# A change to a kernel

A Trainium2 kernel in raw Bass. Each change is traced through the code before it is run; then its result is given, and at the end why.

## The inputs

From the reference program:

~~~python
D_MODEL = 1024
BATCH = 1
SEQ = 256
DEPTH = 2
CHUNK = 64
Q_BLOCK = 128
N_MIXERS = 3
EPS = 1e-6
RET_HEADS = 4
RET_DK = D_MODEL
RET_DV = 2 * D_MODEL
RET_HK = RET_DK // RET_HEADS
RET_HV = RET_DV // RET_HEADS
RET_IN = 2 * RET_DK + 2 * RET_DV
ROPE_BASE = 10000.0
FOX_HEADS = 16
FOX_HD = 64
FOX_W = FOX_HEADS * FOX_HD
FOX_IN = 4 * FOX_W + FOX_HEADS
FOX_FORGET_BIAS = 2.0
GLA_HEADS = 4
GLA_DK = D_MODEL // 2
GLA_DV = D_MODEL
GLA_HK = GLA_DK // GLA_HEADS
GLA_HV = GLA_DV // GLA_HEADS
GLA_RANK = 16
GLA_TAU = 16.0
GLA_IN = 2 * GLA_DK + 2 * GLA_DV + GLA_RANK
MAX_POS_OFFSET = 100000
DEEPNORM_ALPHA = (2.0 * DEPTH) ** 0.25
DEEPNORM_BETA = (8.0 * DEPTH) ** -0.25
LN_EPS = 1e-5
NEG_INF = -1e30
CONV_KERNEL = 31
SHORT_KERNEL = 3
NSA_HEADS = 16
NSA_KV_HEADS = 4
NSA_GROUP = NSA_HEADS // NSA_KV_HEADS
HEAD_DIM = D_MODEL // NSA_HEADS
CMP_BLOCK = 32
CMP_STRIDE = 16
SLC_BLOCK = 64
SLC_TOP_N = 16
SLC_FORCED_LOCAL = 2
FORCE_BONUS = 1e4
WINDOW = 512
NSA_QBLK = 64
def setup_inputs(seed=0):
    out = dict(first_inputs(seed))
    for name, value in second_inputs(seed + 1).items():
        if name != "x":
            out[name + "_2"] = value
    return out
def setup_inputs(seed=0):
    import zlib
    import numpy as np
    out = dict(_drawn_inputs(seed))
    spreads = {}
    factors = {'norm_g': 3.479,
     'fox_b_f': 3.172,
     'fox_q_gain': 8.0,
     'fox_k_gain': 8.0,
     'final_g': 48.484,
     'conf_b_dw_2': 36.952,
     'conf_ln_g_2': 93.876,
     'conf_ln_b_2': 109.505}
    for name, (base, spread) in spreads.items():
        noise = np.random.default_rng([zlib.crc32(name.encode()), seed]).standard_normal(out[name].shape)
        drawn = base * np.exp(spread * noise) if base else spread * noise
        out[name] = __import__('jax').numpy.asarray(drawn.astype(out[name].dtype))
    for name, factor in factors.items():
        out[name] = (out[name] * factor).astype(out[name].dtype)
    return out
~~~

## The kernel

This version passes the check below. Parts that the changes do not touch are left out, as marked.

~~~python
from contextlib import ExitStack
import numpy as np
import concourse.bass as bass
from concourse import mybir
F32 = mybir.dt.float32
I32 = mybir.dt.int32
ACT = mybir.ActivationFunctionType
ALU = mybir.AluOpType
AX = mybir.AxisListType
P = 128
D = 1024
KB = D // P
T = 256
NT = T // P
# ... lines 15 to 20 left out
NE = 8
# ... lines 22 to 34 left out
ALPHA = float((2.0 * 2) ** 0.25)
BIG = 1e30
RING = 3
UNITS = 4
COLS = 512
ROWS = 4
# ... lines 41 to 47 left out
V_DW = V_SC + STAPS
V_LB = V_DW + TAPS
NVEC = V_LB + 3
REGION = 15360
C_IDENT, C_INV = 0, 128
# ... lines 53 to 68 left out
    half = RHK // 2
# ... lines 70 to 92 left out
    half = np.tile(0.5 * np.eye(QUAD, dtype=np.float32), (STACK, 1))
# ... lines 94 to 108 left out
CHUNK_AT = {key: n for n, key in enumerate(PLAN)}
PRE = len(PLAN)
SHIFT, SCALE, GATE = range(3)
MOD_ROWS = KB // 2
# ... lines 113 to 125 left out
LOADED = len(LOADS)
# ... lines 127 to 133 left out
def bank_plan():
# ... lines 135 to 172 left out
    g += [("ffn_y", i, "D") for i in range(4)]
    g += [("x4T", i, "S") for i in range(4)]
    for c in range(2):
        g += [("sc_c", 2 * c + i, "A") for i in range(2)] + [("sc_h", 2 * c + i, "D") for i in range(2)]
# ... lines 177 to 183 stand in the diff
BANKS = bank_plan()
BANK_AT = {(name, i): n for n, (name, i, _) in enumerate(BANKS)}
NBANK = 8
EMPTIER = {"A": "A", "D": "D", "S": "D"}
# ... lines 188 to 192 left out
ALL_EMPTIED = {who: sum(EMPTIER[b[2]] == who for b in BANKS) for who in "AD"}
# ... lines 194 to 210 left out
def build(nc, t, out):
# ... lines 212 to 215 left out
    with ctx:
        def sb(name, shape, dt=F32):
            return ctx.enter_context(nc.sbuf_tensor(name, shape, dt))
        def sem(name):
            return ctx.enter_context(nc.semaphore(name))
# ... lines 221 to 226 left out
        X = nc.alloc_sbuf_tensor_at("X", [P, (KB + 1) * T], F32, offset=xr_at)
        region_at = nc.sbuf_base
        R = nc.alloc_sbuf_tensor_at("R", [P, REGION], F32, offset=region_at)
        H = nc.alloc_sbuf_tensor_at("H", [P, REGION], F32R, offset=region_at)
        fence = sb("fence", [P, REGION])
        const = sb("const", [P, C_END])
        vec = sb("vec", [P, KB, NVEC])
        c_act = sb("c_act", [P, KB])
        mod_col = sb("mod_col", [P, 2, 2 * KB])
        in_scale = sb("in_scale", [P, KB])
        in_shift = sb("in_shift", [P, KB])
        wf_r = sb("wf_r", [P, KB, 2 * FH], F32R)
        w_router = sb("w_router", [P, KB, NE])
        gains = sb("gains", [P, 2])
        qk_gain = sb("qk_gain", [P, 2])
        bf_row = sb("bf_row", [P, FH])
        logf = sb("logf", [P, NT, FH])
        logf_t = sb("logf_t", [P, 2, NT * FH])
        cum = sb("cum", [P, NT, FH])
        mx = sb("mx", [P, 2, 2])
        rsum = sb("rsum", [P, 2, 2])
        rinv = sb("rinv", [P, 2, 2])
        sumsq = sb("sumsq", [P, NT])
        head_sq = sb("head_sq", [P, 2, 8])
        root_in = sb("root_in", [P, 2, 8])
        root_out = sb("root_out", [P, 2, 8])
        neg_half = sb("neg_half", [P, 8])
        stats = sb("stats", [P, NT, 2, 6])
        meanvar = sb("meanvar", [P, NT, 2])
        slot_of = sb("slot_of", [P, NE + 1, NT])
        gate_of = sb("gate_of", [P, NE, NT])
# ... lines 258 to 263 stand in the diff
        psum = ctx.enter_context(nc.psum_tensor("psum", [P, NBANK, 512], F32))
        def region(at, *shape):
            n = int(np.prod(shape))
            v = R[:, at:at + n]
# ... lines 268 to 272 left out
        ident = const[:, C_IDENT:C_IDENT + P]
# ... lines 274 to 289 left out
        rot = R[:, 11264:12288].rearrange("p (a b c) -> p a b c", a=2, b=2)
# ... lines 291 to 301 left out
        fqT = [region(8192, KB, T), X[:, T:T + KB * T].rearrange("p (k t) -> p k t", k=KB)]
# ... lines 303 to 322 left out
        ffn_t = region(13312, 2, 2 * T)
        sc_c = region(4096, 2, 4, T)
        ch = region(6144, KB, STAPS - 1 + T)
        sc_t = region(10240, 4, T)
# ... lines 327 to 332 stand in the diff
        e_acc = region(7168, NT, D)
        e_y = [H[:, 9216:9216 + D], H[:, 14336:14336 + D]]
        y_row = region(9216, D)
        e_sel = [region(10240 + q * NT * P, NT, P) for q in range(2)]
# ... lines 337 to 364 left out
        bank_filled = sem("bank_filled")
        unit_high = sem("unit_high")
        unit_ready = sem("unit_ready")
# ... lines 368 to 374 left out
        emptied = {"A": sem("bank_emptied_by_scalar"), "D": sem("bank_emptied_by_vector")}
# ... lines 376 to 399 left out
        taps_loaded = sem("taps_loaded")
        lg_ready = sem("lg_ready")
        lg_exp = sem("lg_exp")
        mask_ready = sem("mask_ready")
# ... lines 404 to 409 stand in the diff
        down_high = sem("down_high")
        scatter_filled = sem("scatter_filled")
        scatter_emptied = sem("scatter_emptied")
        gu_filled = sem("gu_filled")
        gate_emptied = sem("gate_emptied")
        up_emptied = sem("up_emptied")
        turn_filled = sem("turn_filled")
        turn_high = sem("turn_high")
        turn_emptied = sem("turn_emptied")
# ... lines 419 to 456 left out
        def unit_parts(n, half):
            size = ROWS * D // 2
            src = ring[:, loaded_at(n) % RING, half * size:(half + 1) * size]
            dst = [units[:, (2 * n + half) % UNITS, i, :] for i in range(2)]
            return src, dst
# ... lines 462 to 498 left out
        def sweeps(eng, body, before=None):
# ... lines 500 to 513 left out
        def _(sp):
            def load(at):
                kind, what = LOADS[at]
                if at >= RING:
                    before, m = LOADS[at - RING]
                    if before == "mod":
                        sp.wait_ge(mod_summed, MODS.index(m) + 1)
                    else:
                        sp.wait_ge(unit_ready, 2 * m + 2)
                if kind == "mod":
                    layer, j, half = what
                    dst = as_rows(ring[:, at % RING], MOD_ROWS)
                    src = rows(t["mod_w"][layer], MOD_ROWS * half, MOD_ROWS)[:, :, j * D:(j + 1) * D]
                else:
                    dst, src = pre_load(what)
                    if what == 0:
                        sp.dma_start(dst[:, 0:KB // 2, :], src[:, 0:KB // 2, :]).then_inc(first_half, 16)
                        dst, src = dst[:, KB // 2:, :], src[:, KB // 2:, :]
                sp.dma_start(dst, src).then_inc(slot_filled[at % RING], 16)
            def stack(g):
                sp.wait_ge(emptied["D"], emptied_by(BANK_AT["conf_a", g])[1])
                blocks = slice(2 * g, 2 * g + 2)
                sp.dma_start(u_rows[blocks].rearrange("k p x -> p k x"), u_pad[:, blocks, :]).then_inc(rows_out[g], 16)
                sp.wait_ge(rows_out[g], 16)
                for i in range(STACK):
                    for k8 in (2 * g, 2 * g + 1):
                        sp.dma_start(stacked[i * QUAD:(i + 1) * QUAD, k8 - CONV_BY_VECTOR, :, :],
# ... lines 541 to 543 left out
            sp.dma_start(x[:, :, :], t["x"][0].rearrange("(t p) d -> p t d", p=P)).then_inc(x_loaded, 16)
            for at in range(2, LOADED):
# ... lines 546 to 550 left out
                    stack(3)
                for c in range(1, 5):
                    if at == WEIGHTS_AT[CHUNK_AT["ffn_up", c]]:
                        for n in range(4 * (c - 1), 4 * c):
# ... lines 555 to 562 stand in the diff
                sp.dma_start(x[:, q, :], x_rows[bass.ds(e, 1), :, :].rearrange("o p d -> (o p) d")).then_inc(rows_in, 16)
            def expert(e, q, more, number):
                for j in range(PER_EXPERT):
                    if j == 4 and more:
                        load_rows_of(e + 1, 1 - q)
                    sp.wait_ge(unit_ready, e * (2 * PER_EXPERT) + 2 * (PRE + j - RING) + 2)
                    if j < 2 * PAIRS:
                        w = t["moe_w_gate_2"] if j % 2 == 0 else t["moe_w_up_2"]
                        src = w[0].rearrange("e (k p) n -> e p k n", p=P)[
                            bass.ds(e - number * NE, 1), :, :, (j // 2) * COLS:(j // 2 + 1) * COLS]
                        dst = as_cols(ring[:, (LOADED + j) % RING], KB)
                    else:
                        r = (j - 2 * PAIRS) * ROWS
                        src = t["moe_w_down_2"][0].rearrange("e (r p) n -> e p r n", p=P)[
                            bass.ds(e - number * NE, 1), :, r:r + ROWS, :]
                        dst = as_rows(ring[:, (LOADED + j) % RING], ROWS)
                    sp.dma_start(dst, src.rearrange("o p k n -> (o p) k n")).then_inc(slot_filled[(LOADED + j) % RING], 16)
            sweeps(sp, expert, lambda: load_rows_of(NE, 0))
            for tt in range(NT):
                sp.wait_ge(x_ready, 4 * NT + tt + 1)
                sp.dma_start(out[0, tt * P:(tt + 1) * P, :], x[:, tt, :]).then_inc(out_written, 16)
            sp.wait_ge(out_written, NT * 16)
        @block.tensor
        def _(pe):
            mm = nc.tensor.matmul
            def take_bank(name, i):
                n = BANK_AT[name, i]
                if n >= NBANK:
                    who, count = emptied_by(n - NBANK)
                    pe.wait_ge(emptied[who], count)
                return psum[:, n % NBANK, :]
            def wait_emptied(name, i):
                who, count = emptied_by(BANK_AT[name, i])
                pe.wait_ge(emptied[who], count)
            def unit(n, half, view):
                pe.wait_ge(unit_ready, 2 * n + half + 1)
# ... lines 599 to 603 left out
            def transpose_in(name, src, ready=None):
                banks = [take_bank(name, g) for g in range(4)]
                for tt in range(NT):
                    if ready is not None:
                        ready(tt)
                    for g in range(4):
# ... lines 610 to 612 left out
                        if tt == NT - 1:
                            last.then_inc(bank_filled, 1)
            def token_chunk(name, i, ready=None):
                n = CHUNK_AT[name, i]
                banks = [take_bank(name, NT * i + tt) for tt in range(NT)]
                for half in range(2):
                    w = unit(n, half, lambda a: as_cols(a, 4))
                    for tt in range(NT):
# ... lines 621 to 626 left out
                        if half == 1:
                            last.then_inc(bank_filled, 1)
                    if half == 0:
                        last.then_inc(weights_used, 1)
            def feature_chunk(name, i, ready=None):
                n = CHUNK_AT[name, i]
                w = [unit(n, half, lambda a: as_cols(a, 4)) for half in range(2)]
                for g in range(chunk_width(n) // (2 * P)):
# ... lines 635 to 642 left out
                    last.then_inc(bank_filled, 1)
            def out_product(name, src, blocks, ready):
                banks = [take_bank(OUT_BANKS[name], i) for i in range(4)]
                def block(k, tt, w, cs=(0, 1)):
                    for c in cs:
                        last = product(banks[2 * tt + c], [a[:, k, tt * P:(tt + 1) * P] for a in src],
                                       [a[:, k % 2, c * 512:(c + 1) * 512] for a in w], k == 0, k == blocks - 1)
                        if k == blocks - 1:
                            last.then_inc(bank_filled, 1)
# ... lines 652 to 672 left out
            def transpose_scaled(name, z, n):
                banks = [take_bank(name, g) for g in range(4)]
                for tt in range(NT):
                    for g in range(4):
# ... lines 677 to 681 left out
                        if tt == NT - 1:
                            last.then_inc(bank_filled, 1)
            def mod_sum(layer, j):
# ... lines 685 to 687 left out
                if j == GATE:
                    for c in range(2):
                        if c:
                            b = take_bank("mod_sum_high", layer)
                        mm(b, ones, acc[:, c * 512:(c + 1) * 512], start=True, stop=True).then_inc(bank_filled, 1)
                else:
                    for m in range(KB):
                        last = mm(b[:, m:m + 1], acc[:, m * P:(m + 1) * P], ones[:, 0:1], start=True, stop=True)
                    last.then_inc(bank_filled, 1)
# ... lines 697 to 708 left out
            def ret_scores(h):
# ... lines 710 to 714 left out
                last.then_inc(bank_filled, 1)
            def ret_read(h):
# ... lines 717 to 719 left out
                mm(b, p[:, 0:P], rv[:, 0, cols_h], start=True, stop=True).then_inc(bank_filled, 1)
                b = take_bank("ret_o", 2 * h + 1)
                mm(b, p[:, P:2 * P], rv[:, 0, cols_h], start=True, stop=False)
                mm(b, p[:, 2 * P:3 * P], rv[:, 1, cols_h], start=False, stop=True).then_inc(bank_filled, 1)
# ... lines 724 to 740 left out
            for h in range(RH):
                pe.wait_ge(ret_u_ready, 2 * (h + 1))
                for g in range(2 * h, 2 * h + 2):
# ... lines 744 to 748 left out
                    last.then_inc(bank_filled, 1)
# ... lines 750 to 759 left out
            last.then_inc(bank_filled, 1)
# ... lines 761 to 775 left out
            mm(b[0:FH, 2 * P:3 * P], logf[:, 1, :], tri, start=False, stop=True).then_inc(bank_filled, 1)
# ... lines 777 to 780 left out
            def fox_scores(h):
# ... lines 782 to 788 left out
                last.then_inc(bank_filled, 1)
            def fox_turn(h):
# ... lines 791 to 794 left out
                last.then_inc(bank_filled, 1)
            def fox_read(pair):
# ... lines 797 to 803 left out
                last.then_inc(bank_filled, 1)
# ... lines 805 to 820 left out
            for n, k8 in enumerate(CONV_BY_TENSOR):
# ... lines 822 to 824 left out
                for j in range(GROUPS):
                    for q in range(STACK):
                        last = mm(b[q * QUAD:(q + 1) * QUAD, 0:T], diags[:, n % DIAGS, q * GROUPS + j, :],
                                  stacked[:, n, q, STACK * j:STACK * j + T], start=(j == 0), stop=(j == GROUPS - 1))
                last.then_inc(bank_filled, 1)
            for g in range(4):
                tt, half = g // 2, g % 2
                b = take_bank("conf_cT", g)
# ... lines 833 to 837 left out
                for j in range(4):
                    last = nc.tensor.transpose(b[:, j * P:(j + 1) * P], conv[:, 4 * half + j, tt * P:(tt + 1) * P], ident)
                last.then_inc(bank_filled, 1)
# ... lines 841 to 846 left out
            out_product("ffn_down", ffn_h, FB, lambda g: pe.wait_ge(ffn_low, g + 1))
            transpose_scaled("x4T", z_ffn0, 1)
            for c in range(2):
                for name in ("sc_c", "sc_h", "sc_b"):
# ... lines 851 to 862 stand in the diff
            b = take_bank("rank", 0)
            mm(b[:, 0:NE], tri, chosen[:, 0, :], start=True, stop=True)
            mm(b[:, NE:2 * NE], ones, chosen[:, 0, :], start=True, stop=False)
            mm(b[:, NE:2 * NE], tri, chosen[:, 1, :], start=False, stop=True)
            mm(b[:, 2 * NE:3 * NE], ones, chosen[:, 0, :], start=True, stop=False)
            mm(b[:, 2 * NE:3 * NE], ones, chosen[:, 1, :], start=False, stop=True).then_inc(bank_filled, 1)
            pe.wait_ge(emptied["A"], ALL_EMPTIED["A"])
            pe.wait_ge(emptied["D"], ALL_EMPTIED["D"])
            def expert_unit(e, q, j, half, view):
                pe.wait_ge(unit_ready, e * (2 * PER_EXPERT) + 2 * (PRE + j) + half + 1)
                s = (2 * (PRE + q * PER_EXPERT + j) + half) % UNITS
                return [view(units[:, s, i, :]) for i in range(2)]
            def gather(e, q):
                pe.wait_ge(sel_ready, e + 1)
                for k in range(KB):
# ... lines 878 to 895 stand in the diff
                        last = product(b, [a[:, kk, :] for a in e_x[q]], [a[:, k, :] for a in w], kk == 0, kk == KB - 1)
                    last.then_inc(weights_used if half == 0 else gu_filled, 1)
            def expert(e, q, more, number):
                def turn_bank(i):
                    pe.wait_ge(turn_emptied, turns(e, number) + i + 1)
                    return turn_at(i, q, number)
                def turn_hidden(c):
                    pe.wait_ge(up_emptied, e * PAIRS + c + 3)
                    b = turn_bank(turn_index(c, more, number))
                    for j in range(4):
                        last = nc.tensor.transpose(b[:, j * P:(j + 1) * P],
                                                   e_ht[:, (q * PAIRS + c) % 2, j * P:(j + 1) * P], ident)
                    last.then_inc(turn_filled, 1)
                for j in range(1, 2 * PAIRS):
                    wide_product(e, q, j)
                    if j == 3 and number == 0:
                        pe.wait_ge(down_emptied, e + 1)
                    elif j == 3:
                        pe.wait_ge(scatter_emptied, matmul_returns(e, number) + 1)
# ... lines 915 to 918 left out
                if more:
                    pe.wait_ge(gather_emptied, e + 2)
                for k in range(EB):
# ... lines 922 to 931 left out
                    if k % 4 == 0:
                        c = k // 4
                        pe.wait_ge(turn_emptied, turns(e, number) + 2 + turn_index(c, more, number) + 1)
                    for c in range(2):
                        last = product(psum[:, c, :], [a[:, k, :] for a in e_h],
# ... lines 937 to 940 left out
                if more:
                    wide_product(e + 1, 1 - q, 0)
# ... lines 943 to 945 left out
                for tt in range(NT):
                    for c in range(2):
                        for part in range(2):
                            last = mm(psum[:, 2 * tt + c, :], e_selT[:, tt * P:(tt + 1) * P],
                                      e_y[part][:, c * 512:(c + 1) * 512], start=(part == 0), stop=(part == 1))
                last.then_inc(scatter_filled, 1)
            def start_second():
                pe.wait_ge(scatter_emptied, 2)
# ... lines 954 to 960 stand in the diff
            act.dma_start(const[:, 0:C_TRI], t["const"][:, 0:C_TRI]).then_inc(ident_loaded, 16)
            act.dma_start(pos_i, t["positions"][0:1, :].to_broadcast([P, T])).then_inc(pos_loaded, 16)
            act.dma_start(const[:, C_TRI:C_END], t["const"][:, C_TRI:C_END]).then_inc(const_loaded, 16)
            act.dma_start(vec[:, :, :].rearrange("p k n -> p (k n)"), t["vecs"]).then_inc(vec_loaded, 16)
            def load_small():
                act.dma_start(wf[:, :, :], cols(w_fox, 4 * D, FH)).then_inc(small_loaded, 16)
                act.dma_start(w_router[:, :, :], cols(t["moe_w_router_2"][0], 0, NE)).then_inc(small_loaded, 16)
# ... lines 968 to 972 left out
            def bank(name, i):
                n = BANK_AT[name, i]
                act.wait_ge(bank_filled, n + 1)
                return psum[:, n % NBANK, :]
            def pairs(b):
                return b.rearrange("p (j n) -> p j n", j=2)
            def wait_emptied(name, i):
                who, count = emptied_by(BANK_AT[name, i])
                act.wait_ge(emptied[who], count)
            split = [0]
            def highs_until(n):
                for m in range(split[0], n + 1):
                    parts = used_units(m)
                    for half, narrow in parts:
# ... lines 987 to 992 left out
                        src, dst = unit_parts(m, half)
                        if narrow:
                            src, dst = narrow(src), [narrow(d) for d in dst]
                        nc.scalar.copy(dst[0], src).then_inc(unit_high, 3 - len(parts))
# ... lines 997 to 1031 left out
            def high_in(name, dst, n=4):
                for g in range(n):
                    nc.scalar.copy(dst[:, 2 * g:2 * g + 2, :], pairs(bank(name, g))).then_inc(bank_high, 1)
# ... lines 1035 to 1052 left out
            nc.scalar.copy(wf_r[:, :, 0:FH], wf[:, :, :]).then_inc(wf_ready, 1)
# ... lines 1054 to 1103 left out
            for i in range(FH + 2):
                if i < FH:
                    act.wait_ge(logits_ready, i + 1)
                    if i >= 2:
                        act.wait_ge(bank_filled, BANK_AT["fox_pT", i - 2] + 1)
# ... lines 1109 to 1112 left out
                if i >= 2:
                    h = i - 2
                    if h >= 4:
                        act.wait_ge(bank_filled, BANK_AT["fox_o", (h - 4) // 2] + 1)
                    nc.scalar.copy(probT[:, h % 4, :], bank("fox_pT", h)[:, 0:3 * P]).then_inc(emptied["A"], 1)
# ... lines 1118 to 1187 left out
            nc.scalar.activation(rt[:, 11, :, 0], rt[:, 10, :, 0], ACT.Exp).then_inc(lg_exp, 1)
            act.wait_ge(emptied["D"], ALL_EMPTIED["D"])
            act.dma_start(out_g, t["ln_ffn_g_2"][1:2, :].to_broadcast([P, D])).then_inc(rows_loaded, 16)
            act.dma_start(out_b, t["ln_ffn_b_2"][1:2, :].to_broadcast([P, D])).then_inc(rows_loaded, 16)
            def high(e, q, j):
                s = (LOADED + j) % RING
                act.wait_ge(slot_filled[s], e * (16 * PER_EXPERT // RING) + 16 * ((LOADED + j) // RING + 1))
                for half in range(2):
                    before = (e, j - 2) if j >= 2 else (e - 1, j - 2 + PER_EXPERT)
                    act.wait_ge(*expert_unit_released(*before, half))
                    nc.scalar.copy(*expert_unit_parts(q, j, half, 0)).then_inc(unit_high, 1)
            def gathered(e, q):
                act.wait_ge(gather_filled, e + 1)
                nc.scalar.copy(e_x[q][0].rearrange("p k t -> p (k t)"), psum[:, 0:2, :].rearrange("p b n -> p (b n)")
                               ).then_inc(gather_high, 1)
            def expert(e, q, more, number):
# ... lines 1204 to 1208 left out
                for c in range(PAIRS):
# ... lines 1210 to 1213 left out
                    act.wait_ge(up_emptied, e * PAIRS + c + 1)
                    nc.scalar.activation(e_s[:, (q * PAIRS + c) % 2, :], psum[:, 4 + (q * 2 * PAIRS + 2 * c) % 4, :],
                                         ACT.Silu).then_inc(gate_emptied, 1)
# ... lines 1217 to 1228 left out
                if by_matmul(e, more, number):
                    nc.scalar.copy(e_y[0], psum[:, 0:2, :].rearrange("p b n -> p (b n)")).then_inc(down_high, 1)
                else:
                    nc.scalar.copy(y_row, psum[:, 0:2, :].rearrange("p b n -> p (b n)")).then_inc(down_emptied, 1)
# ... lines 1233 to 1235 left out
                    act.wait_ge(down_emptied, e + 2)
                    act.dma_start(y_rows[bass.ds(e, 1), :, :].rearrange("o p d -> (o p) d"), y_row).then_inc(y_free, 16)
            def start_second():
                act.wait_ge(over_done, 1)
# ... lines 1240 to 1246 stand in the diff
            pool.dma_start(bf_row[:, :], t["fox_b_f"].to_broadcast([P, FH])).then_inc(bf_loaded, 16)
            nc.gpsimd.memset(neg_half[:, :], -0.5).then_inc(gpsimd_step, 1)
            pool.wait_ge(gpsimd_step, 1)
            for n, name in enumerate(ROOTS):
# ... lines 1251 to 1254 left out
                if name == "mix1_1":
# ... lines 1256 to 1264 left out
                    pool.wait_ge(gather_filled, NE)
# ... lines 1266 to 1275 left out
        def _(dve):
            v = nc.vector
            steps = [0]
            def step(ins):
                steps[0] += 1
                ins.then_inc(vector_step, 1)
                dve.wait_ge(vector_step, steps[0])
            def bank(name, i):
                n = BANK_AT[name, i]
                dve.wait_ge(bank_filled, n + 1)
                return psum[:, n % NBANK, :]
            def pairs(b):
                return b.rearrange("p (j n) -> p j n", j=2)
            def wait_emptied(name, i):
                who, count = emptied_by(BANK_AT[name, i])
                dve.wait_ge(emptied[who], count)
# ... lines 1292 to 1297 stand in the diff
                    for half, narrow in parts:
                        dve.wait_ge(unit_high, 2 * m + half + 3 - len(parts))
                        src, dst = unit_parts(m, half)
                        if narrow:
                            src, dst = narrow(src), [narrow(d) for d in dst]
                        low(dst[1], src, dst[0]).then_inc(unit_ready, 3 - len(parts))
                split[0] = max(split[0], n + 1)
            def low_in(name, dst, n=4):
                for g in range(n):
                    dve.wait_ge(bank_high, high_count(BANK_AT[name, g]))
                    low(dst[1][:, 2 * g:2 * g + 2, :], pairs(bank(name, g)), dst[0][:, 2 * g:2 * g + 2, :]
                        ).then_inc(emptied["D"], 1)
            xr_parts = [xr[:, 0], xr[:, 1]]
            def ask_root(name, src, scale, eps):
                n = ROOTS.index(name)
                w = ROOT_WIDTH.get(name, NT)
                v.tensor_scalar(root_in[:, n % 2, 0:w], src, scale, eps, ALU.mult, ALU.add).then_inc(root_asked, 1)
# ... lines 1315 to 1337 left out
            def modulation(layer, j, half):
# ... lines 1339 to 1342 left out
                if half == 0 and n >= 2:
                    before = SUMS[n - 2]
                    name, i = ("mod_sum_high", before[0]) if before[1] == GATE else ("mod_sum", n - 2)
                    dve.wait_ge(bank_filled, BANK_AT[name, i] + 1)
# ... lines 1347 to 1361 left out
            def take_sum(layer, j):
                n = SUMS.index((layer, j))
                if j == GATE:
                    dve.wait_ge(gate_b_loaded[layer], 16)
                    for c in range(2):
                        b = bank("mod_sum_high", layer) if c else bank("mod_sum", n)
                        row = gate[:, c * 512:(c + 1) * 512]
                        v.tensor_tensor(row, row, b, ALU.add).then_inc(emptied["D"], 1)
                    wait_emptied("mod_sum_high", layer)
                else:
                    v.tensor_tensor(mod_col[:, layer, j * KB:(j + 1) * KB], bank("mod_sum", n)[:, 0:KB],
                                    vec[:, :, V_MB + 2 * layer + j], ALU.add).then_inc(emptied["D"], 1)
# ... lines 1374 to 1378 left out
            def normalise(name, n, dst):
                for tt in range(NT):
                    v.tensor_scalar(dst[:, tt, :], x[:, tt, :], rms(name, n, tt), None, ALU.mult).then_inc(xn_ready, 1)
# ... lines 1382 to 1385 left out
            def split_affine(i):
                for g in range(4):
# ... lines 1388 to 1390 left out
                    low(xr[:, 1, 2 * g:2 * g + 2, :], a, high).then_inc(affine_low, 1)
            def gated_residual(name):
                for i in range(4):
# ... lines 1394 to 1396 left out
                    v.tensor_tensor(xi, xi, y_tmp[:, i % 2, :], ALU.add).then_inc(emptied["D"], 1)
# ... lines 1398 to 1436 left out
            def ret_decay(h):
# ... lines 1438 to 1440 left out
                if h >= 2:
                    dve.wait_ge(bank_filled, BANK_AT["ret_o", 2 * (h - 2) + 1] + 1)
# ... lines 1443 to 1486 left out
            def forget_gates():
# ... lines 1488 to 1492 left out
                v.tensor_tensor(f3, f3, b[:, :, 1, :], ALU.add).then_inc(emptied["D"], 1)
# ... lines 1494 to 1500 left out
            def unit_heads(name, key, dst, s):
                for i in range(4):
# ... lines 1503 to 1510 left out
                    v.tensor_reduce(head_sq[:, n % 2, :], fsq[:, n % 2, :].rearrange("p (h d) -> p h d", d=FD),
                                    AX.X, ALU.add).then_inc(fox_sq_used, 1)
# ... lines 1513 to 1530 left out
            v.tensor_scalar(ncumT[0:FH, :], b[0:FH, P:3 * P], -1.0, None, ALU.mult).then_inc(emptied["D"], 1)
# ... lines 1532 to 1534 left out
            for i in range(FH + 3):
# ... lines 1536 to 1556 left out
                if i >= 4 and i % 2 == 0:
# ... lines 1558 to 1561 left out
                    low(fuT[1][:, g, :], u, fuT[0][:, g, :]).then_inc(emptied["D"], 1)
# ... lines 1563 to 1574 left out
            def diagonals(n):
                k8 = CONV_BY_TENSOR[n]
                if n >= DIAGS:
                    dve.wait_ge(bank_filled, BANK_AT["conf_taps", k8 - DIAGS] + 1)
# ... lines 1579 to 1583 left out
            def tap(i, k):
                if k == 0:
                    ins = v.tensor_scalar(conv[:, i, :], u_pad[:, i, 0:T], vec[:, i, V_DW:V_DW + 1],
                                          vec[:, i, V_CB:V_CB + 1], ALU.mult, ALU.add)
                else:
                    dve.wait_ge(vector_step, chain[i])
                    ins = v.scalar_tensor_tensor(conv[:, i, :], u_pad[:, i, k:k + T], vec[:, i, V_DW + k:V_DW + k + 1],
                                                 conv[:, i, :], ALU.mult, ALU.add)
                if k == TAPS - 1:
                    ins.then_inc(conv_ready, 1)
                else:
                    ins.then_inc(vector_step, 1)
# ... lines 1596 to 1598 left out
            for c in range(2):
                lows_until(CHUNK_AT["conf_g", c] + 2)
                for g in range(2 * c, 2 * c + 2):
                    wait_emptied("conf_g", g)
                    v.scalar_tensor_tensor(u_pad[:, 2 * g:2 * g + 2, TAPS - 1:TAPS - 1 + T], half_gate[:, c, 2 * (g % 2):2 * (g % 2) + 2, :],
                                           1.0, pairs(bank("conf_a", g)), ALU.add, ALU.mult).then_inc(emptied["D"], 1)
# ... lines 1605 to 1639 left out
            def statistics(name, y, z, tt):
                for half in range(2):
                    hs = slice(half * 512, (half + 1) * 512)
                    if y is not None:
                        src, count = y(tt, half)
# ... lines 1645 to 1669 left out
            def shift_rows(n, z):
                for tt in range(NT):
                    dve.wait_ge(scaled, 4 * (n - 1) + 2 * tt + 2)
                    v.tensor_tensor(x[:, tt, :], z[:, tt, :], row_b, ALU.add).then_inc(x_ready, 1)
                dve.wait_ge(x_ready, NT * (n + 1))
            def layer_norm(name, n, z, g_row, b_row):
                for tt in range(NT):
# ... lines 1677 to 1681 left out
                    v.scalar_tensor_tensor(x[:, tt, :], z[:, tt, :], r[:, 0:1], b_row, ALU.mult, ALU.add).then_inc(x_ready, 1)
# ... lines 1683 to 1692 left out
            for c in range(6):
                lows_until(CHUNK_AT["ffn_gate", c] + 2)
                for i in range(2 * c, min(2 * c + 2, FB // 2)):
# ... lines 1696 to 1701 left out
                    low(ffn_h[1][:, 2 * i:2 * i + 2, :], pairs(h), ffn_h[0][:, 2 * i:2 * i + 2, :]).then_inc(ffn_low, 1)
# ... lines 1703 to 1705 left out
            lows_until(CHUNK_AT["ffn_down", 5] + 1)
            shifted_low("x4T", xr_parts, 1)
            shift_rows(2, z_ffn0)
            lows_until(CHUNK_AT["ffn_down", 5] + 2)
            step(v.memset(ch[:, :, 0:STAPS - 1], 0.0))
            for c in range(2):
                lows_until(CHUNK_AT["sc_c", c] + 2)
# ... lines 1713 to 1717 left out
                lows_until(CHUNK_AT["sc_h", c] + 2)
                for i in range(4):
                    k8 = 4 * c + i
                    step(v.tensor_scalar(sc_t[:, i, :], ch[:, k8, 0:T], vec[:, k8, V_SC:V_SC + 1], None, ALU.mult))
                    for k in range(1, STAPS):
                        step(v.scalar_tensor_tensor(sc_t[:, i, :], ch[:, k8, k:k + T], vec[:, k8, V_SC + k:V_SC + k + 1],
                                                    sc_t[:, i, :], ALU.mult, ALU.add))
                for g in range(2 * c, 2 * c + 2):
                    u = sc_t[:, 2 * (g % 2):2 * (g % 2) + 2, :]
                    v.tensor_tensor(u, u, pairs(bank("sc_b", g)), ALU.mult).then_inc(emptied["D"], 1)
                    wait_emptied("sc_b", g)
                    step(v.tensor_copy(sc_uT[0][:, 2 * g:2 * g + 2, :], u))
                    low(sc_uT[1][:, 2 * g:2 * g + 2, :], u, sc_uT[0][:, 2 * g:2 * g + 2, :]).then_inc(sc_low, 1)
                dve.wait_ge(sc_low, 2 * c + 2)
# ... lines 1732 to 1744 stand in the diff
            for src, top, hot in ((LG, M, OH1), (LG2, E, OH2)):
                if src == LG2:
                    step(v.scalar_tensor_tensor(rt[:, LG2], rt[:, OH1], -3e38, rt[:, LG], ALU.mult, ALU.add))
                step(v.tensor_reduce(rt[:, top, :, 0], rt[:, src], AX.X, ALU.max))
                step(v.tensor_tensor(rt[:, C], rt[:, src], wide(top), ALU.is_equal))
                step(v.tensor_tensor(rt[:, C], rt[:, C], row8, ALU.mult))
                step(v.tensor_reduce(rt[:, 12, :, 0], rt[:, C], AX.X, ALU.max))
# ... lines 1752 to 1782 stand in the diff
                step(v.scalar_tensor_tensor(rt[:, LG], row8, -float(P), rt[:, LG], ALU.mult, ALU.add))
                for k, hot in enumerate((OH1, OH2)):
                    step(v.tensor_tensor(rt[:, LG2], rt[:, LG], rt[:, hot], ALU.mult))
                    step(v.tensor_reduce(rt[:, 12, :, 0], rt[:, LG2], AX.X, ALU.add))
                    step(v.tensor_scalar(rt[:, 13, :, 0], rt[:, 12, :, 0], float(NE * P - 1), None, ALU.add))
                    v.tensor_copy(place[:, k, :], rt[:, 13, :, 0]).then_inc(place_ready, 1)
                    step(v.tensor_scalar(rt[:, 12, :, 0], rt[:, 13, :, 0], float((NE - 1) * P), None, ALU.is_lt))
                    v.tensor_tensor(gate_back[:, k, :], rt[:, G1 + k, :, 0], rt[:, 12, :, 0], ALU.mult).then_inc(
                        *((down_emptied, 1) if k == 0 else (y_free, 16)))
                    step(v.tensor_tensor(rt[:, 12, :, 0], rt[:, 13, :, 0], rt[:, 12, :, 0], ALU.mult))
                    step(v.tensor_copy(back[:, k, :], rt[:, 12, :, 0]))
                dve.wait_ge(down_emptied, 1)
                dve.wait_ge(y_free, 16)
            def low_unit(e, q, j):
                for half in range(2):
                    dve.wait_ge(unit_high, e * (2 * PER_EXPERT) + 2 * (PRE + j) + half + 1)
                    dst, src = expert_unit_parts(q, j, half, 1)
                    low(dst, src, expert_unit_parts(q, j, half, 0)[0]).then_inc(unit_ready, 1)
            def select(of, q):
                for tt in range(NT):
                    last = v.tensor_scalar(e_sel[q][:, tt, :], const[:, C_IOTA:C_IOTA + P],
                                           slot_of[:, bass.ds(of, 1), tt], None, ALU.is_equal)
                last.then_inc(sel_ready, 1)
            def gathered(e, q):
                dve.wait_ge(gather_high, e + 1)
                low(e_x[q][1].rearrange("p k t -> p (k t)"), psum[:, 0:2, :].rearrange("p b n -> p (b n)"),
                    e_x[q][0].rearrange("p k t -> p (k t)")).then_inc(gather_emptied, 1)
            def expert(e, q, more, number):
                of = e - number * NE
                def turned(c):
                    i = turn_index(c, more, number)
                    dve.wait_ge(turn_high, e * PAIRS + c + 1)
                    low(e_h[1][:, 4 * c:4 * c + 4, :], turn_at(i, q, number).rearrange("p (j n) -> p j n", j=4),
                        e_h[0][:, 4 * c:4 * c + 4, :]).then_inc(turn_emptied, 1)
                for c in range(PAIRS):
# ... lines 1818 to 1820 left out
                    dve.wait_ge(gate_emptied, e * PAIRS + c + 3)
                    dve.wait_ge(gu_filled, e * (2 * PAIRS) + 2 * c + 2)
                    v.tensor_tensor(e_ht[:, (q * PAIRS + c) % 2, :], e_s[:, (q * PAIRS + c) % 2, :],
                                    psum[:, 4 + (q * 2 * PAIRS + 2 * c + 1) % 4, :], ALU.mult).then_inc(up_emptied, 1)
# ... lines 1825 to 1831 left out
                for j in range(2 * PAIRS + 2, PER_EXPERT):
                    low_unit(e, q, j)
                    if j == 2 * PAIRS + 3:
                        if by_matmul(e, more, number):
                            dve.wait_ge(turn_filled, turns(e, number) + PAIRS)
                            v.tensor_copy(e_selT, turn_at(PAIRS - 1, q, number)[:, 0:NT * P]).then_inc(turn_emptied, 1)
# ... lines 1838 to 1841 left out
                if by_matmul(e, more, number):
                    dve.wait_ge(down_high, n + 1)
                    low(e_y[1], psum[:, 0:2, :].rearrange("p b n -> p (b n)"), e_y[0]).then_inc(down_emptied, 1)
# ... lines 1845 to 1849 left out
                dve.wait_ge(scatter_emptied, n + 1)
                dve.wait_ge(returned, 2 * NT)
                for tt in range(NT):
                    last = v.scalar_tensor_tensor(e_acc[:, tt, :],
                                                  psum[:, 2 * tt:2 * tt + 2, :].rearrange("p b n -> p (b n)"),
                                                  gate_of[:, bass.ds(of, 1), tt], e_acc[:, tt, :], ALU.mult, ALU.add)
                last.then_inc(scatter_emptied, 1)
                if not more:
                    dve.wait_ge(scatter_emptied, n + 2)
            def returns(k):
# ... lines 1860 to 1862 left out
                for tt in range(NT):
                    v.scalar_tensor_tensor(e_acc[:, tt, :], x[:, tt, :], gate_back[:, k, tt:tt + 1], e_acc[:, tt, :],
                                           ALU.mult, ALU.add).then_inc(returned, 1)
            def start_second():
                v.tensor_scalar(slot_of[:, :, :], slot_of[:, :, :], float(P), None, ALU.subtract).then_inc(over_done, 1)
                dve.wait_ge(over_done, 1)
                select(0, 0)
                low_unit(NE, 0, 0)
# ... lines 1871 to 1878 stand in the diff
_INS = ['x', 'c', 'positions', 'mod_w', 'mod_b', 'norm_g', 'ret_w_in', 'ret_w_out', 'fox_w_in', 'fox_b_f',
        'fox_q_gain', 'fox_k_gain', 'fox_w_out', 'final_g', 'ln_mix_g_2', 'ln_mix_b_2', 'ln_ffn_g_2',
        'ln_ffn_b_2', 'conf_w_in_2', 'conf_w_dw_2', 'conf_b_dw_2', 'conf_ln_g_2', 'conf_ln_b_2', 'conf_w_out_2',
        'sc_w_in_2', 'sc_w_conv_2', 'sc_w_out_2', 'ffn_w_gate_2', 'ffn_w_up_2', 'ffn_w_down_2',
# ... lines 1883 to 1901 left out
~~~

## The check

Each version is built for the chip and then run in the instruction-level simulator with its race detector on. The run must end, and the outputs must be finite and agree with the reference within bounds. A version can fail by a data race, a semaphore race, a deadlock, NaN or inf, wrong values, a read of memory that it has not written, or a refusal by the build. The simulator fills memory that was never written with NaN and refuses most reads of bytes that still belong to an earlier tile. The race detector takes semaphore waits and drains, with what follows from them, as order. Queue order serves between TensorE's matmuls and transposes, except in the row-tile case below; on another engine it does not order a compute instruction's write after an earlier compute instruction's read, whatever the distance. It also counts as data races, when nothing orders them, two engines on one PSUM bank and 32-partition quadrant, reads included; two matmuls from different row tiles of one tiling mode into one bank and quadrant; and two Pool instructions in which different Q7 cores both read or both write the same 16 partitions, the cores being counted from each operand's start partition. A wait on an engine's compute instruction covers its earlier compute instructions. Most reads of SBUF or PSUM bytes last written under another tensor's name are refused, padding included.

## Change 1, to the kernel above

~~~diff
--- before.py
+++ after.py
@@ -177,7 +177,7 @@
         g += [("sc_b", 2 * c + i, "D") for i in range(2)]
     g += [("sc_y", i, "D") for i in range(4)]
     g += [("x5T", i, "A") for i in range(4)]
-    g += [("route", 0, "D"), ("rank", 0, "D")]
+    g += [("routeT", 0, "D"), ("route", 0, "D"), ("rank", 0, "D")]
     return g
 OUT_BANKS = {"ret_out": "ret_y", "fox_out": "fox_y", "conf_out": "conf_y", "ffn_down": "ffn_y", "sc_out": "sc_y"}
 TOKEN_MAJOR = ("ret_v", "ret_g", "fox_q", "fox_k", "fox_v")
@@ -258,6 +258,7 @@
         gate = sb("gate", [P, D])
         over = sb("over", [1, 1], I32)
         big = sb("big", [1, 2])
+        counts = sb("counts", [1, NE])
         place = sb("place", [P, 2, NT], I32)
         back = sb("back", [P, 2, NT], I32)
         gate_back = sb("gate_back", [P, 2, NT])
@@ -327,6 +328,7 @@
         sc_uT = split_region(0, KB, T)
         x5T = region(4096, KB, T)
         rt = R[:, 10496:10496 + 14 * NT * NE].rearrange("p (i t e) -> p i t e", i=14, t=NT)
+        scoresT = R[0:NE, 10752:10752 + T]
         e_x = [[xr[:, i].rearrange("p k t -> p (k t)")[:, q * D:(q + 1) * D].rearrange("p (k t) -> p k t", k=KB)
                 for i in range(2)] for q in range(2)]
         e_h = split_region(0, EB, P)
@@ -404,6 +406,10 @@
         sel_ready = sem("sel_ready")
         gather_filled = sem("gather_filled")
         gather_high = sem("gather_high")
+        first_gathered = sem("first_gathered")
+        first_high = sem("first_high")
+        first_low = sem("first_low")
+        sums_begun = sem("sums_begun")
         gather_emptied = sem("gather_emptied")
         down_filled = sem("down_filled")
         down_emptied = sem("down_emptied")
@@ -555,8 +561,7 @@
                             sp.dma_start(x_rows[n], t["zeros"]).then_inc(rows_cleared, 16)
             def load_rows_of(e, q):
                 sp.wait_ge(rows_placed, 2 * NT * 16)
-                sp.wait_ge(gate_emptied, 2)
-                sp.wait_ge(up_emptied, 2)
+                sp.wait_ge(sums_begun, NT)
                 sp.wait_ge(gather_filled, e)
                 if isinstance(e, int) and e == NE:
                     sp.wait_ge(returned, 2 * NT)
@@ -851,12 +856,16 @@
                     feature_chunk(name, c, (lambda g: wait_emptied("x4T", g)) if (name, c) == ("sc_c", 0) else None)
             out_product("sc_out", sc_uT, KB, lambda g: pe.wait_ge(sc_low, g + 1))
             transpose_scaled("x5T", z_mix1, 2)
-            wait_emptied("x5T", 3)
+            b = take_bank("routeT", 0)
+            for k in range(KB):
+                if k % 2 == 0:
+                    wait_emptied("x5T", k // 2)
+                last = mm(b[0:NE, 0:T], w_router[:, k, :], x5T[:, k, :], start=(k == 0), stop=(k == KB - 1))
+            last.then_inc(bank_filled, 1)
+            wait_emptied("routeT", 0)
             b = take_bank("route", 0)
             for tt in range(NT):
-                for k in range(KB):
-                    last = mm(b[:, tt * NE:(tt + 1) * NE], x5T[:, k, tt * P:(tt + 1) * P], w_router[:, k, :],
-                              start=(k == 0), stop=(k == KB - 1))
+                last = nc.tensor.transpose(b[:, tt * NE:(tt + 1) * NE], scoresT[:, tt * P:(tt + 1) * P], ident[0:NE, 0:NE])
             last.then_inc(bank_filled, 1)
             chosen = rt[:, 9]
             pe.wait_ge(mask_ready, 1)
@@ -878,18 +887,24 @@
                     for tt in range(NT):
                         last = mm(psum[:, k // 4, (k % 4) * P:(k % 4 + 1) * P], x[:, tt, k * P:(k + 1) * P],
                                   e_sel[q][:, tt, :], start=(tt == 0), stop=(tt == NT - 1))
+                    if k == KB // 2 - 1:
+                        last.then_inc(first_gathered, 1)
                 last.then_inc(gather_filled, 1)
             def gather_rows(e, q):
                 pe.wait_ge(rows_in, 16 * e)
                 for k in range(KB):
                     last = nc.tensor.transpose(psum[:, k // 4, (k % 4) * P:(k % 4 + 1) * P], x[:, q, k * P:(k + 1) * P], ident)
                 last.then_inc(gather_filled, 1)
-            def wide_product(e, q, j):
+            def wide_product(e, q, j, first=False):
                 b = psum[:, 4 + (q * 2 * PAIRS + j) % 4, :]
-                if j == 0:
+                if first:
+                    pe.wait_ge(first_low, 1)
+                elif j == 0:
                     pe.wait_ge(gather_emptied, e + 1)
                 pe.wait_ge(gate_emptied if j % 2 == 0 else up_emptied, e * PAIRS + j // 2 + 1)
                 for half in range(2):
+                    if first and half == 1:
+                        pe.wait_ge(gather_emptied, 1)
                     w = expert_unit(e, q, j, half, lambda a: as_cols(a, 4))
                     for k in range(4):
                         kk = 4 * half + k
@@ -954,7 +969,7 @@
                 gather_rows(NE, 0)
                 wide_product(NE, 0, 0)
             gather(0, 0)
-            wide_product(0, 0, 0)
+            wide_product(0, 0, 0, first=True)
             sweeps(pe, expert, start_second)
         @block.scalar
         def _(act):
@@ -1240,7 +1255,10 @@
                 high(NE, 0, 0)
                 high(NE, 0, 1)
                 gathered(NE, 0)
-            gathered(0, 0)
+            act.wait_ge(first_gathered, 1)
+            nc.scalar.copy(e_x[0][0][:, 0:4, :], psum[:, 0, :].rearrange("p (k t) -> p k t", k=4)).then_inc(first_high, 1)
+            act.wait_ge(gather_filled, 1)
+            nc.scalar.copy(e_x[0][0][:, 4:8, :], psum[:, 1, :].rearrange("p (k t) -> p k t", k=4)).then_inc(gather_high, 1)
             sweeps(act, expert, start_second)
         @block.gpsimd
         def _(pool):
@@ -1292,6 +1310,10 @@
             def low(dst, src, high):
                 return v.tensor_tensor(dst, src, high.bitcast(F32), ALU.subtract)
             split = [0]
+            def low_half(m, half):
+                dve.wait_ge(unit_high, 2 * m + half + 1)
+                src, dst = unit_parts(m, half)
+                low(dst[1], src, dst[0]).then_inc(unit_ready, 1)
             def lows_until(n):
                 for m in range(split[0], n + 1):
                     parts = used_units(m)
@@ -1732,13 +1754,14 @@
                 lows_until(CHUNK_AT["sc_b", c] + 2)
             lows_until(CHUNK_AT["sc_out", 1] + 1)
             normed("mix1", 3, from_banks("sc_y"), z_mix1)
+            step(v.memset(rt[:, :, :, :], 0.0))
+            step(v.memset(slot_of[:, :, :], -1.0))
             shift_rows(3, z_mix1)
             LG, M, E, C, OH1, LG2, OH2, G1, G2, CH, DIF, EX = range(12)
             row8 = desc.unsqueeze(1).to_broadcast([P, NT, NE])
             def wide(i):
                 return rt[:, i, :, 0:1].to_broadcast([P, NT, NE])
-            lows_until(CHUNK_AT["sc_out", 1] + 2)
-            step(v.memset(rt[:, :, :, :], 0.0))
+            v.tensor_copy(scoresT, bank("routeT", 0)[0:NE, 0:T]).then_inc(emptied["D"], 1)
             v.tensor_copy(rt[:, LG].rearrange("p t e -> p (t e)"), bank("route", 0)[:, 0:NT * NE]
                           ).then_inc(emptied["D"], 1)
             wait_emptied("route", 0)
@@ -1752,31 +1775,31 @@
                 step(v.tensor_tensor(rt[:, hot], row8, wide(12), ALU.is_equal))
             v.tensor_tensor(rt[:, CH], rt[:, OH1], rt[:, OH2], ALU.add).then_inc(mask_ready, 1)
             v.tensor_tensor(rt[:, DIF, :, 0], rt[:, E, :, 0], rt[:, M, :, 0], ALU.subtract).then_inc(lg_ready, 1)
-            dve.wait_ge(lg_exp, 1)
-            step(v.tensor_scalar(rt[:, 13, :, 0], rt[:, EX, :, 0], 1.0, None, ALU.add))
-            step(v.reciprocal(rt[:, G1, :, 0], rt[:, 13, :, 0]))
-            step(v.tensor_tensor(rt[:, G2, :, 0], rt[:, G1, :, 0], rt[:, EX, :, 0], ALU.mult))
-            step(v.tensor_tensor(rt[:, C], rt[:, OH1], wide(G1), ALU.mult))
-            step(v.tensor_tensor(rt[:, LG2], rt[:, OH2], wide(G2), ALU.mult))
-            step(v.tensor_tensor(gate_of[:, :, :].rearrange("p e t -> p t e"), rt[:, C], rt[:, LG2], ALU.add))
+            low_half(CHUNK_AT["sc_out", 1] + 2, 0)
             b = bank("rank", 0)
             step(v.tensor_tensor(rt[:, C], b[:, 0:NT * NE].rearrange("p (t e) -> p t e", t=NT), rt[:, CH], ALU.mult))
-            step(v.memset(slot_of[:, :, :], -1.0))
             v.tensor_scalar(slot_of[:, 0:NE, :].rearrange("p e t -> p t e"), rt[:, C], -1.0, None, ALU.add
                             ).then_inc(scatter_emptied, 1)
-            for q in range(2):
-                v.tensor_scalar(e_acc[:, q, 0:512], x[:, q, 0:512], ALPHA, None, ALU.mult).then_inc(gate_emptied, 1)
-                v.tensor_scalar(e_acc[:, q, 512:1024], x[:, q, 512:1024], ALPHA, None, ALU.mult).then_inc(up_emptied, 1)
-            for q in range(2):
-                step(v.tensor_reduce(big[:, q:q + 1], b[0:1, 2 * NE:3 * NE], AX.X, ALU.max))
-                ins = v.tensor_scalar(over[:, :], big[:, q:q + 1], float(P), None, ALU.is_gt)
-                ins.then_inc(turn_emptied, 1)
-            dve.wait_ge(turn_emptied, 2)
-            v.tensor_copy(big[:, 0:1], b[0:1, 0:1]).then_inc(emptied["D"], 1)
+            v.tensor_copy(counts[:, :], b[0:1, 2 * NE:3 * NE]).then_inc(emptied["D"], 1)
             dve.wait_ge(emptied["D"], ALL_EMPTIED["D"])
             dve.wait_ge(scatter_emptied, 1)
-            dve.wait_ge(up_emptied, 2)
-            dve.wait_ge(gate_emptied, 2)
+            v.memset(big[:, 0:1], 0.0).then_inc(gate_emptied, 2)
+            v.memset(big[:, 1:2], 0.0).then_inc(up_emptied, 2)
+            def gates():
+                dve.wait_ge(lg_exp, 1)
+                step(v.tensor_scalar(rt[:, 13, :, 0], rt[:, EX, :, 0], 1.0, None, ALU.add))
+                step(v.reciprocal(rt[:, G1, :, 0], rt[:, 13, :, 0]))
+                step(v.tensor_tensor(rt[:, G2, :, 0], rt[:, G1, :, 0], rt[:, EX, :, 0], ALU.mult))
+                step(v.tensor_tensor(rt[:, LG], rt[:, OH1], wide(G1), ALU.mult))
+                step(v.tensor_tensor(rt[:, LG2], rt[:, OH2], wide(G2), ALU.mult))
+                step(v.tensor_tensor(gate_of[:, :, :].rearrange("p e t -> p t e"), rt[:, LG], rt[:, LG2], ALU.add))
+            def first_sums(q):
+                v.tensor_scalar(e_acc[:, q, :], x[:, q, :], ALPHA, None, ALU.mult).then_inc(sums_begun, 1)
+            def overflow():
+                for q in range(2):
+                    step(v.tensor_reduce(big[:, q:q + 1], counts[:, :], AX.X, ALU.max))
+                    v.tensor_scalar(over[:, :], big[:, q:q + 1], float(P), None, ALU.is_gt).then_inc(turn_emptied, 1)
+                dve.wait_ge(turn_emptied, 2)
             def places():
                 step(v.tensor_scalar(rt[:, LG], rt[:, C], float(P), float((NE - 1) * P), ALU.is_gt, ALU.mult))
                 step(v.tensor_tensor(rt[:, LG], rt[:, LG], rt[:, C], ALU.add))
@@ -1871,8 +1894,20 @@
                 low_unit(NE, 0, 1)
                 gathered(NE, 0)
             select(0, 0)
+            low_half(CHUNK_AT["sc_out", 1] + 2, 1)
+            dve.wait_ge(first_high, 1)
+            low(e_x[0][1][:, 0:4, :], psum[:, 0, :].rearrange("p (k t) -> p k t", k=4), e_x[0][0][:, 0:4, :]
+                ).then_inc(first_low, 1)
+            dve.wait_ge(gather_high, 1)
+            low(e_x[0][1][:, 4:8, :], psum[:, 1, :].rearrange("p (k t) -> p k t", k=4), e_x[0][0][:, 4:8, :]
+                ).then_inc(gather_emptied, 1)
+            gates()
             places()
-            gathered(0, 0)
+            for q in range(NT):
+                first_sums(q)
+            dve.wait_ge(up_emptied, 2)
+            overflow()
+            dve.wait_ge(sums_begun, NT)
             sweeps(dve, expert, start_second)
             layer_norm("out", 4, e_acc, out_g, out_b)
     return nc
~~~

### Trace

1. The hunks, in order.
- `bank_plan`: `("routeT", 0, "D")` goes before `route`, so `route` and `rank` move up one bank index and `ALL_EMPTIED["D"]` grows by 1.
- New SBUF tensor `counts` [1, 8].
- `scoresT = R[0:8, 10752:11008]`.
- Semaphores `first_gathered`, `first_high`, `first_low`, `sums_begun`.
- SP `load_rows_of`: the waits on `gate_emptied` and `up_emptied` become `sums_begun >= 2`.
- PE routing: a [8, 256] product, then two transposes. PE `gather` signals after k = 3. `wide_product` takes `first`.
- PE call with `first=True`. Act: two half copies of `e_x`.
- DVE: `low_half`; the memsets of `rt` and `slot_of` move up; `scoresT` is copied; the chunk's lows are split; gates, first sums and overflow become functions that run after the gather.

2. Bank plan. The tail is `sc_y` 0-3, `x5T` 0-3, `routeT`, `route`, `rank`. With `NBANK = 8`, `routeT` reuses the bank of `sc_y` 0, `route` that of `sc_y` 1 and `rank` that of `sc_y` 2, all emptied by DVE in `normed`. DVE then adds one `emptied["D"]` for each of `routeT`, `route` (its copy) and `rank` (the `counts` copy), in list order. The three increments match the three entries, so `ALL_EMPTIED["D"]` is reached.

3. Routing operands. `mm(b[0:NE, 0:T], w_router[:, k, :], x5T[:, k, :])` has K = 128, M = 8, N = 256, which is one bank at most. `start` is at k = 0 and `stop` at k = 7, one group in the bank. The transpose takes [8, 128] with `ident[0:8, 0:8]` and gives [128, 8] at columns 0:8 and 8:16. Nothing accumulates, so a second bit clear in that bank is harmless; the Trainium skill's PSUM page says that the clear removes bits and not data. Each score is still summed over k = 0..7 in fp32, then moved.

4. Does each x5T block exist when it is read? k = 0 waits `wait_emptied("x5T", 0)`, k = 2 waits bank 1, k = 6 waits bank 3. A bank holds two feature blocks of 256 columns, as `pairs` shows. The Act lines that write x5T are left out. A bank's release follows its last read there, and the `x4T` consumer uses the same per-bank wait. Nothing printed contradicts this.

5. scoresT bytes. `rt` covers 10496 to 10720 and `scoresT` 10752 to 11008, so they are disjoint. `sc_t` (10240 to 11264) overlaps both; its accesses are DVE ones, ordered by `step`, `wait_emptied("sc_b", g)` and `sc_low`. The `scoresT` write waits for `bank_filled` of `routeT`, which follows the x5T transposes on PE. PE waits `wait_emptied("routeT", 0)` before its transposes. All is under the name R.

6. Early memset of `rt`. It now precedes `shift_rows(3, z_mix1)`. Does z_mix1 share those bytes? Its placement is left out. In the passing order the memset stood behind `lows_until`, which waits `unit_high`. That z_mix1 lies elsewhere is likely, but not shown. `slot_of` has its own tensor, and its later write follows a `step`.

7. Units. With m = PRE + 1, `lows_until(... + 1)` leaves the split at PRE + 1. `low_half` waits `2*m + half + 1`, the value of the general form for two parts, and adds 1 each time. PE needs this chunk only at j = 1. SP needs `unit_ready >= 2*(PRE+1)+2` at j = 4 before it overwrites that ring slot, so the later DVE reads are protected. Act already made those highs without needing anything DVE now does later.

8. Gather split. k = 0..3 goes to bank 0 and k = 4..7 to bank 1, with `first_gathered` at k = 3. Act reads bank 0 while PE writes bank 1. DVE reads bank 0 after `first_high`, while Act may read bank 1; DVE reads bank 1 after `gather_high`. PE's product writes bank 4. No two engines meet on a bank. Half 0 uses kk 0..3 after `first_low`; half 1 uses 4..7 after `gather_emptied >= 1`. `gather_high` and `gather_emptied` still get exactly 1 for expert 0.

9. Initial counts. `gate_emptied` and `up_emptied` each start at 2 from one memset, as before in total. Can Act's first `gate_emptied` increment precede DVE's? Act waits `up_emptied >= 1`, which only the second DVE memset gives, and that wait covers the first. DVE's wait for `gate_emptied >= 3` is thus met by one set of increments.

10. Freed order: PE and Act can now start expert 0 before `gates()` and `places()` finish. Does Act's write of `e_s` hit `rt`? The placement of `e_s` is left out, but `rt` lies inside `e_sel[1]` (10496 to 10752), which must live beside `e_s`; DVE writes `e_sel[1]` only after `places`. Writes of `e_h` follow the turns, which wait `turn_emptied >= 1`, given in `overflow()` after `places()` and the first sums. `e_h` at 0 also misses `rt`.

11. `down_emptied` and `y_free`: `places` adds 1 and 16. PE waits `down_emptied >= 1` at j = 3, and the turns wait for `overflow()`, so Act's increments for expert 0 cannot come first.

12. Gates. They now use LG as scratch instead of C, because C already holds the ranks that `places` reads. LG is rewritten first in `places`; G1 and G2 are ready before `gate_back`; row 13 is reused behind steps. CH is read after `bank("rank", 0)`, whose PE producer waited `mask_ready`.

13. First sums. `sums_begun` reaches 2 after `x` is read. SP's row load waits for it, for `rows_placed`, and for `gather_filled >= 1`, so it cannot overwrite `x` early. SP blocks at j = 4 with j = 0..3 issued, which is enough for DVE to get there: no cycle. DVE waits `sums_begun` before accumulating on `e_acc`.

14. Overflow. `counts` is covered by the ALL_EMPTIED wait. The two memsets of `big` are covered by `up_emptied >= 2`, and `over` by `step` and `turn_emptied >= 2`. The lines of `sweeps` that read `over` are left out. SP has no wait on ALL_EMPTIED, so its read must already rest on something else; after a first expert each engine's waits follow `overflow()`. This is the residual risk, not a shown fault.

15. Weighing. No printed line yields a race, a deadlock or a wrong value. The riskiest new access is expert 0's work running beside `places()`; it is closed by `rt` lying within `e_sel[1]` and by `overflow()` coming after `places()` ahead of every turn. The forecast is that the version passes, with the unseen read of `over` as the main doubt.

Verdict before the run: it passes the check (chance of passing: 82 in 100).

### Result

The version passed the check.

## Why change 1 passed

A near version failed with a semaphore race:

~~~text
SemaphoreRace: PE (I-6286) waits for semaphore $183 gate_emptied >= 2, which can be met by Activation (I-12585) (incremented it to 2) and also by DVE (I-15956) (incremented it to 3): on hardware the wait may pass after either.
~~~

From that version to this one:

~~~diff
--- before.py
+++ after.py
@@ -410,4 +410,5 @@
         first_high = sem("first_high")
         first_low = sem("first_low")
+        sums_begun = sem("sums_begun")
         gather_emptied = sem("gather_emptied")
         down_filled = sem("down_filled")
@@ -561,6 +562,5 @@
             def load_rows_of(e, q):
                 sp.wait_ge(rows_placed, 2 * NT * 16)
-                sp.wait_ge(gate_emptied, 2)
-                sp.wait_ge(up_emptied, 2)
+                sp.wait_ge(sums_begun, NT)
                 sp.wait_ge(gather_filled, e)
                 if isinstance(e, int) and e == NE:
@@ -1784,4 +1784,6 @@
             dve.wait_ge(emptied["D"], ALL_EMPTIED["D"])
             dve.wait_ge(scatter_emptied, 1)
+            v.memset(big[:, 0:1], 0.0).then_inc(gate_emptied, 2)
+            v.memset(big[:, 1:2], 0.0).then_inc(up_emptied, 2)
             def gates():
                 dve.wait_ge(lg_exp, 1)
@@ -1793,6 +1795,5 @@
                 step(v.tensor_tensor(gate_of[:, :, :].rearrange("p e t -> p t e"), rt[:, LG], rt[:, LG2], ALU.add))
             def first_sums(q):
-                v.tensor_scalar(e_acc[:, q, 0:512], x[:, q, 0:512], ALPHA, None, ALU.mult).then_inc(gate_emptied, 1)
-                v.tensor_scalar(e_acc[:, q, 512:1024], x[:, q, 512:1024], ALPHA, None, ALU.mult).then_inc(up_emptied, 1)
+                v.tensor_scalar(e_acc[:, q, :], x[:, q, :], ALPHA, None, ALU.mult).then_inc(sums_begun, 1)
             def overflow():
                 for q in range(2):
@@ -1894,5 +1895,4 @@
                 gathered(NE, 0)
             select(0, 0)
-            first_sums(0)
             low_half(CHUNK_AT["sc_out", 1] + 2, 1)
             dve.wait_ge(first_high, 1)
@@ -1904,8 +1904,9 @@
             gates()
             places()
-            first_sums(1)
+            for q in range(NT):
+                first_sums(q)
+            dve.wait_ge(up_emptied, 2)
             overflow()
-            dve.wait_ge(up_emptied, 2)
-            dve.wait_ge(gate_emptied, 2)
+            dve.wait_ge(sums_begun, NT)
             sweeps(dve, expert, start_second)
             layer_norm("out", 4, e_acc, out_g, out_b)
~~~

The easiest place to break is `gate_emptied`. It serves DVE's starting credits and also Act's increment after each Silu. PE's product for j = 2 waits for `e * PAIRS + j // 2 + 1` = 2.

In the near version DVE gave one credit in `first_sums(0)`, before the gather's lows, and the second in `first_sums(1)`, after `gates()` and `places()`. Of DVE's starting credits, Act's first Silu waits in the printed lines only for `up_emptied >= 1`, so nothing shown ordered it against DVE's second credit. The message names this: PE's wait for 2 can be met by Activation, which made it 2, and also by DVE, which made it 3.

The passing version gives both credits at once, in `v.memset(big[:, 0:1], 0.0).then_inc(gate_emptied, 2)`, followed by the memset that adds 2 to `up_emptied`. Act waits `up_emptied >= 1`, which only that second memset can meet first, and the check says a wait on an engine's compute instruction covers its earlier compute instructions. PE's waits for 1 and 2 therefore have one source, and Act's first Silu makes 3.

The delayed sums now count on `sums_begun`, which `load_rows_of` and DVE wait on for `NT` = 2. The rule, one possible set of increments per wait, comes from the message.

On a chip. No chip run of this version is shown, and a pass in the simulator leaves that open.

The trace in hindsight. The forecast was right. Step 9 decided it: both credits come from one memset, and `up_emptied >= 1` holds Act back behind them. Step 13 adds that `sums_begun` protects `x` and `e_acc`. Step 4 rests on left-out Act writes, step 6 on the unseen place of z_mix1, step 10 on the unseen `e_s` and `turns`, and step 14 on the unseen read of `over`. Its "SP has no wait on ALL_EMPTIED" holds for printed lines only, since part of `sweeps` is left out. The run settles these doubts for the check.

To carry over. When starting credits on a semaphore that another engine also increments are moved later or split around its first work, list for each early wait value every increment that could reach it. Keep each increment that a wait does not count ordered after that wait or after the increments that it counts, or count the moved work on its own semaphore.
